# A change to a kernel

A Trainium2 kernel in raw Bass. Each change is traced through the code before it is run; then its result is given, and at the end why.

## The inputs

From the reference program:

~~~python
D_MODEL = 1024
BATCH = 1
SEQ = 256
DEPTH = 1
DEC_BATCH = 1
DEC_SEQ = 512
PAST_LEN = 128
EPS = 1e-6
NEG_INF = -1e30
N_Q_HEADS = 16
N_KV_HEADS = 4
Q_PER_KV = N_Q_HEADS // N_KV_HEADS
HEAD_DIM = 64
ATTN_WIDTH = N_Q_HEADS * HEAD_DIM
KV_WIDTH = N_KV_HEADS * HEAD_DIM
WINDOW = 128
ATTN_BLOCK = 128
ROPE_THETA = 10000.0
D_INNER = 2 * D_MODEL
SSM_HEAD_DIM = 64
N_SSM_HEADS = D_INNER // SSM_HEAD_DIM
N_SSM_GROUPS = 4
HEADS_PER_GROUP = N_SSM_HEADS // N_SSM_GROUPS
D_STATE = 128
BC_WIDTH = N_SSM_GROUPS * D_STATE
CONV_DIM = D_INNER + 2 * BC_WIDTH
CONV_W = 7
CHUNK = 128
N_EXPERT_GROUPS = 4
EXPERTS_PER_GROUP = 8
N_EXPERTS = N_EXPERT_GROUPS * EXPERTS_PER_GROUP
TOP_K = 2
D_EXPERT = 512
ROW_BLOCK = 128
PROJ_SIZES = (ATTN_WIDTH, KV_WIDTH, KV_WIDTH, D_INNER, CONV_DIM, N_SSM_HEADS, N_SSM_HEADS, D_MODEL, D_MODEL)
D_PROJ = sum(PROJ_SIZES)
kernel_name = 'hybrid_swa_ssd_hmoe_encoder'
~~~

The reference program's inputs, by name, type and shape:

~~~text
x_prompt: float32 [1, 256, 1024]
x_sample: float32 [1, 512, 1024]
norm_mix: float32 [1, 1024]
w_in: float32 [1, 1024, 8768]
q_norm: float32 [1, 64]
k_norm: float32 [1, 64]
attn_sink: float32 [1, 16]
conv_w: float32 [1, 7, 3072]
conv_b: float32 [1, 3072]
a_log_fwd: float32 [1, 32]
a_log_bwd: float32 [1, 32]
dt_bias_fwd: float32 [1, 32]
dt_bias_bwd: float32 [1, 32]
d_skip: float32 [1, 32]
ssm_norm: float32 [1, 2048]
w_out_attn: float32 [1, 1024, 1024]
w_out_ssm: float32 [1, 2048, 1024]
w_o: float32 [1, 1024, 1024]
norm_ffn: float32 [1, 1024]
w_router_group: float32 [1, 1024, 4]
b_router_group: float32 [1, 4]
w_router_expert: float32 [1, 1024, 32]
b_router_expert: float32 [1, 32]
w_gate: float32 [1, 32, 1024, 512]
w_up: float32 [1, 32, 1024, 512]
w_down: float32 [1, 32, 512, 1024]
~~~

## The kernel

This version passes the check below. Parts that the changes do not touch are left out, as marked.

~~~python
from contextlib import ExitStack
import concourse.bass as bass
import numpy as np
from concourse import mybir
F32 = mybir.dt.float32
I32 = mybir.dt.int32
F32R = mybir.dt.float32r
ALU = mybir.AluOpType
ACT = mybir.ActivationFunctionType
AX = mybir.AxisListType
P = 128
SEQS = (256, 512)
TOK = sum(SEQS)
NT = TOK // P
FIRST = (0, SEQS[0] // P)
TILES = tuple(n // P for n in SEQS)
D = 1024
KD = D // P
# ... lines 19 to 23 left out
DI = 2 * D
SG, SH, SP_ = 4, 32, 64
HPG = SH // SG
GW = HPG * SP_
# ... lines 28 to 37 left out
RAW = sum(n + 2 * PAD for n in SEQS)
CONV = RAW - 2 * PAD
POS = [t * P + (2 * PAD if t >= FIRST[1] else 0) for t in range(NT)]
NG, NE_G, NEXP = 4, 8, 32
DE = 512
KE = DE // P
CAP = 96
NBLK = -(-TOK // CAP)
NOV = (2 * TOK - 1) // CAP
ZW = D // 4
EARLY = 2
# ... lines 49 to 51 left out
RING = 3
# ... lines 53 to 56 left out
FRONT, SIDES, LAST_SIDES = 3, 9, 9
SSD_SIDES = FRONT + (SG - 1) * SIDES + LAST_SIDES
ATT_SIDES = SIDE_TILES - SSD_SIDES
ATT_PIECE = SG * GC + SSD_SIDES
OUT_PIECE = ATT_PIECE + ATT_SIDES
# ... lines 62 to 64 left out
CHUNKS, CHUNK_COLS = 6, 2 * D
# ... lines 66 to 118 left out
def open_stage(core):
    nc, own = core.nc, ExitStack()
    def sb(name, shape, dt=F32):
        return own.enter_context(nc.sbuf_tensor(name, shape, dt))
    def sem(name):
        return own.enter_context(nc.semaphore(name))
    return own, sb, sem
def passing_semaphores(core):
    core.passing = []
    def sem(name):
        core.passing.append(core.nc.alloc_semaphore(name))
        return core.passing[-1]
# ... lines 131 to 137 left out
class Pair:
    def __init__(self, sb, name, shape):
        self.high, self.low = sb(f"{name}_high", shape, F32R), sb(f"{name}_low", shape, F32R)
def products(pe, out, lhs, rhs):
    last, n = None, len(lhs)
    for k in range(n):
        for m, (a, b) in enumerate(((0, 0), (0, 1), (1, 0))):
            last = pe.matmul(out, lhs[k][a], rhs[k][b], start=(k == 0 and m == 0), stop=(k == n - 1 and m == 2))
    return last
def h_parts(core, at, width):
    return [(core.h.high[:, k, at:at + width], core.h.low[:, k, at:at + width]) for k in range(KD)]
def by_sequence(s):
    return slice(FIRST[s] * P, FIRST[s] * P + SEQS[s])
# ... lines 151 to 159 left out
def refined_root(dve, out, mean, part):
# ... lines 161 to 166 left out
    return dve.tensor_tensor(out, out, part, ALU.mult)
def front(core):
    nc = core.nc
    own, sb, _ = open_stage(core)
    sem = passing_semaphores(core)
    LOADS = ((0, 1), (1, 1), (2, 2), (4, 2))
    AHEAD = 3
    H2 = 2 * SH
    FIRST_BANK = (6, 7, 5)
    with own:
        x_all = sb("x_all", [P, NT, D])
        square = sb("norm_square", [P, D])
        mean = sb("norm_mean", [P, NT])
        rstd = sb("norm_rstd", [P, NT])
        h = [sb(f"norm_h{u}", [P, D]) for u in range(2)]
        hT = [sb(f"norm_hT{u}", [P, 4, P]) for u in range(2)]
        w_pair = Pair(sb, "w_dt", [P, KD, H2])
        raw = sb("dt_raw", [P, NT, H2])
        low = sb("dt_low", [P, NT, H2])
# ... lines 186 to 189 left out
        side = [sb(f"front_side{n}", [P, TOK]) for n in range(FRONT)]
# ... lines 191 to 196 left out
        w_high_ok, w_low_ok = sem("dt_w_high_ok"), sem("dt_w_low_ok")
        dt_mm, raw_ok, rate_ok, a_ok = sem("dt_mm"), sem("dt_raw_ok"), sem("dt_rate_ok"), sem("dt_a_ok")
        soft_ok, sums_done, exp_in_ok, exp_ok, sumT_ok, sumT_out = (
            sem("dt_soft_ok"), sem("dt_sums_done"), sem("dt_exp_in_ok"), sem("dt_exp_ok"),
            sem("dt_sumT_ok"), sem("dt_sumT_out"))
        first_mm, first_left, second_left, side_out = (
# ... lines 203 to 205 left out
        with nc.Block() as block:
            @block.sync
            def _(sp):
# ... lines 209 to 216 left out
                for n in range(FRONT):
                    sp.wait_ge(first_left, n + 1)
                    sp.wait_ge(second_left, n + 1)
                    sp.dma_start(core.projected[n * P:(n + 1) * P, :], side[n][:, :]).then_inc(side_out, 16)
                    if n == FRONT - 2:
                        sp.wait_ge(sumT_ok, 2)
# ... lines 223 to 225 left out
                sp.wait_ge(side_out, 16 * FRONT)
            @block.tensor
            def _(pe):
# ... lines 229 to 240 left out
                def steps(s):
                    if s:
                        pe.wait_ge(dtT_ok, s)
                    pe.wait_ge(w_low_ok, 1)
                    pe.wait_ge(first_low_ok, FIRST[s] + TILES[s])
                    pe.wait_ge(second_low_ok, FIRST[s] + TILES[s])
                    products(pe, core.bank[4][0:H2, 0:SEQS[s]], weights, h_parts(core, FIRST[s] * P, SEQS[s]))\
                        .then_inc(dtT_mm, 1)
                def first(n):
                    core.pieces.ready(pe, n)
                    products(pe, core.bank[FIRST_BANK[n]][:, 0:SEQS[0]], core.pieces.parts(n),
                             h_parts(core, 0, SEQS[0])).then_inc(first_mm, 1)
                def second(n):
                    products(pe, core.bank[1 + n][:, 0:SEQS[1]], core.pieces.parts(n),
                             h_parts(core, SEQS[0], SEQS[1])).then_inc(core.pieces.done, 2)
                pe.sem_inc(core.pieces.done, 2 * RING)
# ... lines 257 to 278 stand in the diff
                                     a[:, :, d * SH:(d + 1) * SH], start=True, stop=True)
# ... lines 280 to 282 left out
                for d in range(2):
                    for t in range(NT):
                        out = core.bank[6 - d][0:SH, t * P:(t + 1) * P] if t < 4 else \
# ... lines 286 to 292 stand in the diff
                act.dma_start(core.feat[:, :], core.d["features"]).then_inc(core.params_in, 16)
                act.dma_start(core.row[:, :], core.d["rows"][0:R_FFN].partition_broadcast(P)).then_inc(core.params_in, 16)
                def squares(t):
                    act.wait_ge(x_in[max(n for n, (t0, _) in enumerate(LOADS) if t0 <= t)], 16)
                    act.activation(square[:, :], x_all[:, t, :], ACT.Square, scale=D ** -0.5,
                                   accum_out=mean[:, t:t + 1]).then_inc(mean_ok, 1)
                    act.drain()
                def step_parts(s):
                    act.wait_ge(dtT_mm, s + 1)
                    act.activation(dtT[:, by_sequence(s)], core.bank[4][0:H2, 0:SEQS[s]], ACT.Copy)\
                        .then_inc(dtT_ok, 1)
                def leave_first(n):
                    act.wait_ge(first_mm, n + 1)
                    act.activation(side[n][:, by_sequence(0)], core.bank[FIRST_BANK[n]][:, 0:SEQS[0]], ACT.Copy)\
                        .then_inc(first_left, 1)
                def leave_second(n):
                    core.pieces.finished(act, n, 1)
                    act.activation(side[n][:, by_sequence(1)], core.bank[1 + n][:, 0:SEQS[1]], ACT.Copy)\
                        .then_inc(second_left, 1)
                    round_piece(act, core, n + RING)
                for t in range(AHEAD):
                    squares(t)
                for t in range(NT):
                    if t + AHEAD < NT:
                        squares(t + AHEAD)
                    for j in range(2):
                        act.wait_ge(gained, 2 * t + j + 1)
                        act.activation(core.h.high[:, 4 * j:4 * j + 4, t * P:(t + 1) * P], hT[j][:, :, :],
                                       ACT.Copy).then_inc(high_ok, 1)
                    if t == 0:
                        act.wait_ge(core.w_dt_in, 16)
# ... lines 324 to 348 stand in the diff
                pool.sem_inc(core.pieces.split, RING)
# ... lines 350 to 355 left out
                for t in range(NT):
                    if t + AHEAD < NT:
                        roots(t + AHEAD)
                    pool.wait_ge(high_ok, 2 * t + 1)
# ... lines 360 to 369 stand in the diff
                    dve.wait_ge(rstd_ok, t + 1)
# ... lines 371 to 377 left out
                for t in range(NT):
# ... lines 379 to 390 left out
                    dve.tensor_tensor(core.h.low[at], hT[1][:, :, :], core.h.high[at].bitcast(F32),
                                      ALU.subtract).then_inc(second_low_ok, 1)
                    if t == 0:
                        dve.wait_ge(w_high_ok, 1)
                        dve.tensor_tensor(w_pair.low[:, :, :], core.w_dt[:, :, :], w_pair.high[:, :, :].bitcast(F32),
                                          ALU.subtract).then_inc(w_low_ok, 1)
# ... lines 397 to 427 left out
TURN = GC + SIDES
# ... lines 429 to 449 left out
class Pieces:
    def __init__(self, core, sb):
        self.raw = [sb(f"w_raw{u}", [P, KD, P]) for u in range(RING)]
        self.pair = [Pair(sb, f"w_w{u}", [P, KD, P]) for u in range(RING)]
# ... lines 454 to 474 left out
    def finished(self, eng, n, s):
        eng.wait_ge(self.done, 2 * RING + 2 * n + s + 1)
    def multiply(self, pe, u, out, s, rhs):
        products(pe, out[:, 0:SEQS[s]], self.parts(u), rhs).then_inc(self.done, 1)
    def parts(self, u):
        return [(self.pair[u].high[:, k, :], self.pair[u].low[:, k, :]) for k in range(KD)]
# ... lines 481 to 484 left out
def lower_piece(pool, core, n):
    core.pieces.lower(pool, n, n % RING)
def tile_parts(pair, s):
    return [(pair.high[:, k, by_sequence(s)], pair.low[:, k, by_sequence(s)]) for k in range(KD)]
def ssd_groups(core):
    nc = core.nc
    own, sb, _ = open_stage(core)
    core.passed = core.passing
    sem = passing_semaphores(core)
# ... lines 494 to 505 left out
    with own:
        w = core.pieces
        raw = [sb(f"ssd_conv_in{u}", [P, RAW]) for u in range(2)]
# ... lines 509 to 517 left out
        part = sb("ssd_part", [P, GW])
        side = sb("ssd_side", [P, TOK])
# ... lines 520 to 527 left out
        diff_ok, capped, exp_ok, decay_ok, y_mm, y_ok = (
# ... lines 529 to 552 left out
        with nc.Block() as block:
            @block.sync
            def _(sp):
# ... lines 556 to 570 left out
                def store(g, t):
                    into = core.y_ssd[t * P:(t + 1) * P, bass.ds(g * GW, GW)]
# ... lines 573 to 672 left out
            def _(act):
# ... lines 674 to 689 left out
                def decay(g, t):
                    act.wait_ge(capped, NT * g + t + 1)
                    for d in range(2):
                        for e in range(HPG):
                            part = decays[t % NDEC][:, d, e, :]
# ... lines 695 to 879 left out
def attention(core):
    nc = core.nc
    own, sb, _ = open_stage(core)
    core.passed = core.passing
    sem = passing_semaphores(core)
    NQT, NQKT, NV = HQ * HD // P, NQK * HD // P, HKV * HD // P
    TILE = (*range(NQT, NQKT), *range(NQT))
# ... lines 887 to 906 left out
    with own:
        side = [sb(f"att_side{u}", [P, TOK]) for u in range(2)]
# ... lines 909 to 912 left out
        part = [buffers[:, (3 + u) * TOK:(4 + u) * TOK] for u in range(2)]
# ... lines 914 to 932 left out
        with nc.Block() as block:
            @block.sync
            def _(sp):
                rows = core.projected.rearrange("(n p) t -> p n t", p=P)
# ... lines 937 to 941 left out
                def zeros(c):
                    rows = core.y_rows[:, c * ZW:(c + 1) * ZW].rearrange("(b p) z -> p b z", p=P)
# ... lines 944 to 1157 left out
            def _(dve):
# ... lines 1159 to 1166 left out
                def rotated(i):
# ... lines 1168 to 1174 left out
                    into = raw_tile(TILE[i])
# ... lines 1176 to 1231 left out
def outputs(core):
    nc = core.nc
    own, sb, sem = open_stage(core)
    core.passed = core.passing
    NZ, OUT, NZS, NGATE = DI // P, D // P, 3, 3
# ... lines 1237 to 1240 left out
    with own:
        yb = [sb(f"ssm_yb{u}", [P, NT, P]) for u in range(2)]
        zs = [sb(f"ssm_zs{u}", [P, TOK]) for u in range(NZS)]
# ... lines 1244 to 1250 stand in the diff
        gate_in = [sem(f"out_gate_in{u}") for u in range(NGATE)]
        half_in = [sem(f"out_half_in{u}") for u in range(2)]
        attn_high_ok, attn_ok = sem("attn_high_ok"), sem("attn_ok")
        tr_mm, silu_ok, gated, high_ok, sq_ok, summed, y_ok = (
# ... lines 1255 to 1262 left out
        with nc.Block() as block:
            @block.sync
            def _(sp):
                def tile(ct):
# ... lines 1267 to 1269 left out
                    if ct >= NZS:
                        sp.wait_ge(sq_ok, ct - NZS + 1)
                        sp.wait_ge(y_ok, ct - NZS + 1)
                    sp.dma_start(zs[ct % NZS][:, :], core.projected[(Z_TILE + ct) * P:(Z_TILE + ct + 1) * P, :])\
                        .then_inc(zs_in[ct % NZS], 16)
                def load_gate(i):
                    if i >= OUT + NGATE:
                        sp.wait_ge(gates_used, i - OUT - NGATE + 1)
# ... lines 1278 to 1282 left out
                def store_half(c):
                    sp.wait_ge(evicted, OUT + c + 1)
                    sp.dma_start(core.halves[c * P:(c + 1) * P, :], half[c % 2][:, :]).then_inc(half_out[c % 2], 16)
                def load_half(c):
                    for u in range(2):
                        sp.wait_ge(half_out[u], 16 * (OUT // 2))
                    if c >= 2:
                        sp.wait_ge(evicted, 2 * OUT + c - 1)
# ... lines 1291 to 1296 left out
                for m in range(3 * OUT):
# ... lines 1298 to 1300 left out
                    if m < OUT:
                        load_gate(m + 2)
                    elif m < 2 * OUT:
                        store_half(m - OUT)
# ... lines 1305 to 1310 stand in the diff
                            load_gate(OUT + c + 2)
                            load_half(c + 2)
                    if OUT_PIECE + 2 * RING + m < ALL_PIECES:
                        load_piece(sp, core, OUT_PIECE + 2 * RING + m)
            @block.tensor
            def _(pe):
# ... lines 1317 to 1325 left out
                def project(m):
# ... lines 1327 to 1330 left out
                    pair = (attn, first, attn)[m // OUT]
                    for s in range(2):
                        if m == 0 and s == 0:
# ... lines 1334 to 1336 left out
                            last.then_inc(core.pieces.done, 1)
                        else:
                            core.pieces.multiply(pe, n % RING, core.bank[2 * (m % 2) + s], s, tile_parts(pair, s))
                for m in range(3 * OUT):
                    if m == OUT:
                        pe.wait_ge(y_ok, CUT)
                    if m == 2 * OUT:
                        pe.wait_ge(y_ok, NZ)
# ... lines 1345 to 1358 left out
            def _(act):
# ... lines 1360 to 1362 left out
                def tile(ct):
                    if ct == CUT:
                        core.pieces.finished(act, OUT_PIECE + OUT - 1, 1)
                    pair, k = y_pair(ct)
# ... lines 1367 to 1403 left out
            def _(dve):
# ... lines 1405 to 1412 left out
                def low(ct):
                    pair, k = y_pair(ct)
# ... lines 1415 to 1447 left out
                for k in range(KD):
                    dve.wait_ge(attn_high_ok, k + 1)
                    dve.tensor_tensor(attn.low[:, k, :], merged[:, k, :], attn.high[:, k, :].bitcast(F32),
                                      ALU.subtract).then_inc(attn_ok, 1)
# ... lines 1452 to 1471 left out
def mix_and_route(core):
    nc = core.nc
# ... lines 1474 to 1480 stand in the diff
        mean, rstd = sb("mix_mean", [P, NT]), sb("mix_rstd", [P, NT])
        h2 = [sb(f"mix_h2_{u}", [P, D]) for u in range(2)]
        h2T = [sb(f"mix_h2T{u}", [P, KD, P]) for u in range(2)]
# ... lines 1484 to 1492 left out
        both, before = sb("r_both", [P, NT, NEXP]), sb("r_before", [P, NT + 1, NEXP])
        ranks = sb("r_ranks", [P, 2, NT * NEXP])
        w_o_flat = wo[:, :, :].rearrange("p k n -> p (k n)")
# ... lines 1496 to 1504 stand in the diff
            sem("mix_rstd_ok"), sem("mix_h2_ok"), sem("mix_tr_mm"), sem("mix_tr_free"), sem("mix_r_mm"))
        exp_in_ok, exp_ok, both_ok, rank_mm, table_ok, table_mm, slots_ok = (
            sem(f"r_{n}") for n in ("exp_in_ok", "exp_ok", "both_ok", "rank_mm", "table_ok", "table_mm", "slots_ok"))
# ... lines 1508 to 1532 stand in the diff
            def _(pe):
# ... lines 1534 to 1545 stand in the diff
                    for j in range(2):
                        n = 2 * t + j
# ... lines 1548 to 1575 left out
                    last = pe.matmul(core.bank[5][0:CAP, 0:2 * NEXP], at_slot[:, j, :], of_expert[:, j, :],
                                     start=(j == 0), stop=(j == 2 * NT - 1))
# ... lines 1578 to 1583 stand in the diff
                        act.wait_ge(h2_out[t % 2], 32 * (t // 2))
# ... lines 1585 to 1590 stand in the diff
                        if t >= 2 and j == 0:
                            act.wait_ge(r_mm, t - 1)
# ... lines 1593 to 1600 stand in the diff
            @block.gpsimd
# ... lines 1602 to 1610 stand in the diff
                for e in range(2):
# ... lines 1612 to 1617 stand in the diff
                    for j in range(2):
                        half = x[:, t, j * 512:(j + 1) * 512]
# ... lines 1620 to 1624 left out
                    if t >= 2:
# ... lines 1626 to 1633 stand in the diff
                    n = values.shape[-1]
                    wide = [P, NT, n]
                    then(dve.tensor_tensor(cand, values, peak.unsqueeze(2).to_broadcast(wide), ALU.is_equal))
                    then(dve.tensor_tensor(cand, cand, order.unsqueeze(1).to_broadcast(wide), ALU.mult))
# ... lines 1638 to 1664 left out
                dve.tensor_tensor(ratio[:, :], e_top[:, 1, :], e_top[:, 0, :], ALU.subtract).then_inc(exp_in_ok, 1)
# ... lines 1666 to 1687 left out
                then(dve.tensor_reduce(core.rank[:, :], ranks[:, :, :].rearrange("p n (t e) -> p (n t) e", e=NEXP),
                                       AX.X, ALU.add))
                slots = [P, 2 * NT, CAP]
# ... lines 1691 to 1702 stand in the diff
def lower_early(dve, core, c):
    dve.wait_ge(core.e_high_ok, c + 1)
    dve.tensor_tensor(core.pair[c].low[:, :], core.raw[c][:, :], core.pair[c].high[:, :].bitcast(F32),
                      ALU.subtract).then_inc(core.e_low_ok, 1)
def gather_rows(pool, core, e):
    pool.indirect_dma_start(
        out=core.e_x[e % 2][:, :], out_offset=None, in_=core.h2_rows[:, :],
        in_offset=bass.IndirectOffsetOnAxis(ap=core.slot_row[:, e:e + 1], axis=0),
# ... lines 1711 to 1720 stand in the diff
    PAIRS = 4
    GATE, UP, TURN, OUT, ACT_T = 0, 2, 3, 5, 7
    def gate_up(e, c):
        return 6 * e - 2 + c
    def down(e, c, last=False):
        return 6 * e + (4 if last else 8) + c
    def slot(u, c):
        return (c + (0 if u else 2)) % PAIRS
    with own:
        pair = core.pair + [Pair(sb, f"e_w{n}", [P, CHUNK_COLS]) for n in range(EARLY, PAIRS)]
# ... lines 1731 to 1740 left out
        x_in, high_ok, low_ok, used = core.e_x_in, core.e_high_ok, core.e_low_ok, sem("e_used")
        x_tr, xh_ok, xl_ok, silu_ok, hidden_ok, h_tr, hh_ok, hl_ok, y_ok, sum_ok = (
            sem(f"e_{n}") for n in ("x_tr", "xh_ok", "xl_ok", "silu_ok", "hidden_ok", "h_tr", "hh_ok", "hl_ok", "y_ok",
                                    "sum_ok"))
        def load_next(sp, e, c, position):
            sp.wait_ge(low_ok, position + 1)
            load_chunk(sp, core, e, c)
        def round_chunk(act, n, at, c, turn):
            act.wait_ge(core.raw_in[c], 16 * turn + 16)
            if at is not None:
                act.wait_ge(used, at - PAIRS + 1)
            act.activation(pair[n].high[:, :], core.raw[c][:, :], ACT.Copy).then_inc(high_ok, 1)
        def lower_chunk(dve, n, at, c):
            dve.wait_ge(high_ok, at + 1)
            dve.tensor_tensor(pair[n].low[:, :], core.raw[c][:, :], pair[n].high[:, :].bitcast(F32),
                              ALU.subtract).then_inc(low_ok, 1)
# ... lines 1757 to 1774 left out
        def pe_expert(pe, e, u, i, first=False, last=False):
# ... lines 1776 to 1792 left out
        def pe_down(pe, e, u, n, last=False):
            pe.wait_ge(hl_ok, e + 1)
            if not (isinstance(e, int) and e == 0):
                pe.wait_ge(y_ok, e)
# ... lines 1797 to 1799 left out
        def act_rows(act, e, u):
            act.wait_ge(x_tr, e + 1)
            for j in range(2):
                act.activation(xT[u].high[:, 4 * j:4 * j + 4, :],
                               core.bank[TURN + j][:, 0:4 * CAP].rearrange("p (k r) -> p k r", k=4),
                               ACT.Copy).then_inc(xh_ok, 1)
        def act_out(act, e, u, i, last=False):
            act.wait_ge(used, down(e, 1, last) + 1)
# ... lines 1808 to 1810 left out
            last.then_inc(y_ok, 1)
        def act_expert(act, e, u, i, first=False, last=False):
# ... lines 1813 to 1817 left out
            if not first:
                for c in range(2):
                    round_chunk(act, slot(u, 4 + c), down(e - 1, c), 4 + c, e - 1)
# ... lines 1821 to 1826 stand in the diff
            act.activation(hT[u].high[:, :, :], core.bank[ACT_T][:, 0:KE * CAP].rearrange("p (k r) -> p k r", k=KE),
                           ACT.Copy).then_inc(hh_ok, 1)
# ... lines 1829 to 1831 left out
        def dve_rows(dve, e, u):
            for j in range(2):
                dve.wait_ge(xh_ok, 2 * e + j + 1)
                k = slice(4 * j, 4 * j + 4)
                dve.tensor_tensor(xT[u].low[:, k, :],
                                  core.bank[TURN + j][:, 0:4 * CAP].rearrange("p (k r) -> p k r", k=4),
                                  xT[u].high[:, k, :].bitcast(F32), ALU.subtract).then_inc(xl_ok, 1)
        def dve_expert(dve, e, u, first=False, last=False):
# ... lines 1840 to 1847 left out
            dve.scalar_tensor_tensor(hidden[u][:, :], silu[u][:, :], core.slot_weight[:, bass.ds(e, 1)],
                                     core.bank[UP][0:CAP, :], ALU.mult, ALU.mult).then_inc(hidden_ok, 1)
# ... lines 1850 to 1855 stand in the diff
            if not last:
                for c in range(2, 4):
                    lower_chunk(dve, slot(1 - u, c), gate_up(e + 1, c), c)
        def sp_expert(sp, e, first=False, ahead=2):
            if not first:
                for c in range(2):
                    load_next(sp, e, 4 + c, down(e - 1, c))
            if ahead == 2:
                for c in range(4):
                    load_next(sp, e + 2, c, gate_up(e + 1, c))
        def pool_expert(pool, e):
# ... lines 1867 to 1869 left out
            pool.wait_ge(y_ok, e + 1)
            pool.indirect_dma_start(
                out=core.y_rows[:, :], out_offset=bass.IndirectOffsetOnAxis(ap=core.slot_row[:, e:e + 1], axis=0),
                in_=y[e % 2][:, :], in_offset=None,
                bounds_check=2 * TOK - 1, oob_is_err=False).then_inc(y_out[e % 2], 16)
        def overflows(dve):
            def then(*_):
                dve.drain()
# ... lines 1878 to 1899 left out
        END = [slot(0, c) for c in range(2)]
        with nc.Block() as block:
            @block.sync
            def _(sp):
                for c in range(EARLY, 4):
                    load_next(sp, 1, c, c)
                sp_expert(sp, 0, first=True)
                sp_expert(sp, 1)
                with sp.Fori(1, LAST) as i:
# ... lines 1909 to 1915 stand in the diff
                rows = core.y_rows.rearrange("(n t p) d -> t p n d", n=2, p=P)
                for t in range(NT):
                    sp.dma_start(core.raw[t][:, :].rearrange("p (n d) -> p n d", n=2), rows[t]).then_inc(pair_in[t], 16)
# ... lines 1919 to 1934 left out
            def _(act):
# ... lines 1936 to 1938 left out
                act_expert(act, 0, 0, 0, first=True)
                act_expert(act, 1, 1, 0)
                with act.Fori(1, LAST) as i:
                    for u in range(2):
# ... lines 1943 to 1950 stand in the diff
                pool.wait_ge(core.zero_out, 16 * (D // ZW))
# ... lines 1952 to 1956 left out
            def _(dve):
# ... lines 1958 to 1963 left out
                with dve.Fori(1, LAST) as i:
                    for u in range(2):
# ... lines 1966 to 1973 stand in the diff
                        last = dve.tensor_tensor(core.x1[:, t, :], core.x1[:, t, :],
                                                 core.raw[t][:, n * D:(n + 1) * D], ALU.add)
# ... lines 1976 to 1978 left out
def overflow_blocks(core):
    nc = core.nc
    own, sb, sem = open_stage(core)
    with own:
# ... lines 1983 to 1993 left out
        rows_in, loaded, take_ok, x_mm, xt_ok, give_tr, give_ok, gate_up_mm, silu_ok, act_ok, down_mm, y_ok = (
# ... lines 1995 to 2008 left out
        with nc.Block() as block:
# ... lines 2010 to 2119 left out
            def _(act):
                def body(b):
# ... lines 2122 to 2127 left out
                    last.then_inc(y_ok, 1)
                each_block(act, body)
def build(nc, d, out_prompt, out_sample, stages=None):
    core = Core()
    core.nc, core.d = nc, d
    core.out = (out_prompt, out_sample)
# ... lines 2134 to 2138 left out
    core.x_tile = lambda t: tile_rows((d["x_prompt"], d["x_sample"]), t)
    core.out_tile = lambda t: tile_rows(core.out, t)
    core.w_in = w_in
    core.w_in_cols = lambda col, width: w_in[:, :, bass.ds(col, width)]
    w_out_ssm = d["w_out_ssm"].rearrange("o (f k p) n -> (o p) f k n", p=P, f=2)
    w_out_attn = d["w_out_attn"].rearrange("o (k p) n -> (o p) k n", p=P)
    def piece_source(n):
# ... lines 2146 to 2148 left out
        columns = slice(c * P, (c + 1) * P)
        return w_out_ssm[:, f - 1, :, columns] if f else w_out_attn[:, :, columns]
    core.piece_source = piece_source
    core.y_ssd = nc.dram_tensor("y_ssd", (TOK, DI), F32, kind="Internal").ap()
    core.h2_rows = nc.dram_tensor("h2_rows", (2 * TOK, D), F32, kind="Internal").ap()
    core.y_rows = nc.dram_tensor("y_rows", (2 * TOK, D), F32, kind="Internal").ap()
    core.projected = nc.dram_tensor("projected", (SIDE_TILES * P, TOK), F32, kind="Internal").ap()
    core.halves = nc.dram_tensor("halves", (D, TOK), F32, kind="Internal").ap()
    core.sums = [nc.dram_tensor(f"decay_sums{u}", (SH, TOK), F32, kind="Internal").ap() for u in range(2)]
    core.expert_rows = lambda name, e, k: (d[name].rearrange("o e (p k) n -> (o e) p k n", k=k)
                                           [bass.ds(e, 1), :, :, :].rearrange("e p k n -> (e p) k n"))
    core.expert_cols = lambda name, e: (d[name].rearrange("o e (k p) n -> (o e) p k n", p=P)
                                        [bass.ds(e, 1), :, :, :].rearrange("e p k n -> (e p) k n"))
# ... lines 2162 to 2169 stand in the diff
        core.counts, core.shift = sb("counts", [P, NEXP]), sb("shift", [P, NEXP])
        core.slot_row, core.slot_weight = sb("slot_row", [CAP, NEXP], I32), sb("slot_weight", [CAP, NEXP])
        core.overflow = sb("overflow", [1, NBI + 1], I32)
        core.zeros = sb("zeros", [P, ZW])
        core.zero_out = life.enter_context(nc.semaphore("zero_out"))
        core.bank = [life.enter_context(nc.psum_tensor(f"bank{n}", [P, 512], F32)) for n in range(8)]
        core.ident, core.upper, core.lower, core.strict, core.ones = (
# ... lines 2177 to 2182 stand in the diff
            with ExitStack() as mixer:
                with ExitStack() as projections:
                    core.pieces = Pieces(core, lambda *args: sb(*args, of=projections))
                    with ExitStack() as normed:
                        core.h = Pair(lambda *args: sb(*args, of=normed), "h", [P, KD, TOK])
                        scan = normed.enter_context(ExitStack())
                        steps = scan.enter_context(ExitStack())
# ... lines 2190 to 2200 left out
                        with ExitStack() as heads:
# ... lines 2202 to 2206 left out
                            core.qk = right("qk", [P, HQ * HD // P, TOK], heads)
# ... lines 2208 to 2214 stand in the diff
                core.x1 = sb("x1", [P, NT, D], of=moe)
                core.e_x = [sb(f"e_x{u}", [CAP, D], of=moe) for u in range(2)]
                core.e_x_in = [life.enter_context(nc.semaphore(f"e_x_in{u}")) for u in range(2)]
                core.e_high_ok, core.e_low_ok = (life.enter_context(nc.semaphore(f"e_{n}")) for n in ("high_ok", "low_ok"))
# ... lines 2219 to 2255 left out
~~~

## The check

Each version is built for the chip and then run in the instruction-level simulator with its race detector on. The run must end, and the outputs must be finite and agree with the reference within bounds. A version can fail by a data race, a semaphore race, a deadlock, NaN or inf, wrong values, a read of memory that it has not written, or a refusal by the build. The simulator fills memory that was never written with NaN and refuses most reads of bytes that still belong to an earlier tile.

## Change 1, to the kernel above

~~~diff
--- before.py
+++ after.py
@@ -257,22 +257,19 @@
                 pe.wait_ge(const_in, 16)
                 for t in range(NT):
                     transposes(t)
-                    if t == 2:
-                        steps(0)
-                    if t > 2:
-                        first(t - 3)
-                steps(1)
-                second(0)
+                for s in range(2):
+                    steps(s)
+                first(0)
                 for t in range(NT):
                     s = 0 if t < FIRST[1] else 1
                     pe.wait_ge(dtT_ok, s + 1)
                     last = pe.transpose(core.bank[0][:, t * H2:(t + 1) * H2], dtT[:, t * P:(t + 1) * P],
                                         core.ident[0:H2, 0:H2])
                 last.then_inc(dt_mm, 1)
-                second(1)
+                for n in range(1, FRONT):
+                    first(n)
                 pe.wait_ge(a_ok, 1)
                 pe.wait_ge(first_left, FRONT)
-                pe.wait_ge(second_left, 1)
                 tri = (core.upper, core.lower)
                 for d in range(2):
                     last = pe.matmul(core.bank[4][:, d * NT * SH:(d + 1) * NT * SH], tri[d],
@@ -286,7 +283,10 @@
                             core.bank[d][0:SH, (t - 4) * P:(t - 3) * P]
                         last = pe.matmul(out, a[:, t, d * SH:(d + 1) * SH], tri[d], start=True, stop=True)
                     last.then_inc(sums_done, 1)
-                second(2)
+                second(0)
+                pe.wait_ge(sumT_ok, 2)
+                for n in range(1, FRONT):
+                    second(n)
             @block.scalar
             def _(act):
                 act.dma_start(core.const[:, :], core.d["constants"][:, 0:C_LATE]).then_inc(const_in, 16)
@@ -324,25 +324,24 @@
                         act.activation(w_pair.high[:, :, :], core.w_dt[:, :, :], ACT.Copy).then_inc(w_high_ok, 1)
                     if 0 < t <= FRONT:
                         round_piece(act, core, t - 1)
-                    if t == NT - 2:
-                        step_parts(0)
                 act.activation(rate[:, :], core.row[:, R_ALOG:R_ALOG + H2], ACT.Exp).then_inc(rate_ok, 1)
-                for n in range(FRONT):
-                    leave_first(n)
-                step_parts(1)
-                leave_second(0)
+                for s in range(2):
+                    step_parts(s)
+                leave_first(0)
                 act.wait_ge(raw_ok, 1)
                 act.activation(low[:, :, :], low[:, :, :], ACT.Exp)
                 act.drain()
                 act.activation(low[:, :, :], low[:, :, :], ACT.Ln, bias=core.ones[:, 0:1]).then_inc(soft_ok, 1)
                 act.wait_ge(dt_ok, 1)
                 act.activation(tab["log_dt"], tab["log_dt"], ACT.Ln)
-                leave_second(1)
+                for n in range(1, FRONT):
+                    leave_first(n)
                 act.wait_ge(exp_in_ok, 1)
                 for name in ("reach", "to_end", "decay"):
                     last = act.activation(tab[name], tab[name], ACT.Exp)
                 last.then_inc(exp_ok, 1)
-                leave_second(2)
+                for n in range(FRONT):
+                    leave_second(n)
             @block.gpsimd
             def _(pool):
                 pool.memset(core.zeros[:, :], 0.0)
@@ -360,10 +359,8 @@
                     at = (slice(None), slice(0, 4), slice(t * P, (t + 1) * P))
                     pool.tensor_tensor(core.h.low[at], hT[0][:, :, :], core.h.high[at].bitcast(F32),
                                        ALU.subtract).then_inc(first_low_ok, 1)
-                    if t >= FRONT:
-                        lower_piece(pool, core, t - FRONT)
-                for n in range(FRONT):
-                    lower_piece(pool, core, n + RING)
+                for n in range(2 * FRONT):
+                    lower_piece(pool, core, n)
             @block.vector
             def _(dve):
                 def scaled(t):
@@ -1244,7 +1241,11 @@
         square, total, rstd = sb("ssm_square", [P, TOK]), sb("ssm_total", [P, TOK]), sb("ssm_rstd", [P, TOK])
         gate = [sb(f"out_gate{u}", [P, TOK]) for u in range(NGATE)]
         half = [sb(f"out_half{u}", [P, TOK]) for u in range(2)]
-        first, attn = Pair(sb, "ssm_y", [P, KD, TOK]), Pair(sb, "attn", [P, KD, TOK])
+        attn = Pair(sb, "attn", [P, KD, TOK])
+        half_way = ExitStack()
+        first = Pair(lambda name, shape, dt: core.right(name, shape, half_way, dt), "ssm_y", [P, KD, TOK])
+        half_way.close()
+        core.wo = core.right("mix_wo", [P, KD, D], core.mixer)
         merged = core.mergedT
         yb_in = [sem(f"ssm_yb_in{u}") for u in range(2)]
         zs_in = [sem(f"ssm_zs_in{u}") for u in range(NZS)]
@@ -1305,6 +1306,12 @@
                         if m == 2 * OUT - 1:
                             for c in range(2):
                                 load_half(c)
+                            sp.wait_ge(y_ok, NZ)
+                            core.pieces.finished(sp, OUT_PIECE + 2 * OUT - 1, 1)
+                            w_view = core.d["w_o"].rearrange("o (k p) n -> (o p) k n", p=P)
+                            for j in range(4):
+                                ks = slice(2 * j, 2 * j + 2)
+                                sp.dma_start(core.wo[:, ks, :], w_view[:, ks, :]).then_inc(core.wo_in[j], 16)
                     else:
                         c = m - 2 * OUT
                         if c + 2 < OUT:
@@ -1474,7 +1481,7 @@
     own, sb, sem = open_stage(core)
     NL = NG + NEXP
     with own:
-        wo = sb("mix_wo", [P, KD, D])
+        wo = core.wo
         wr = sb("mix_wr", [P, KD, NL])
         gain_ffn = sb("mix_gain", [P, D])
         x = core.x1
@@ -1496,9 +1503,13 @@
         at_slot = w_o_flat[:, 0:2 * NT * CAP].rearrange("p (j s) -> p j s", s=CAP)
         of_expert = w_o_flat[:, 2 * D:2 * D + 4 * NT * NEXP].rearrange("p (j s) -> p j s", s=2 * NEXP)
         none = sb("r_none", [CAP, NEXP])
+        w_high = [part for n in range(2) for part in (core.pair[n].high, core.pair[n].low)]
+        w_low, m_pair = core.wo_low, core.m_pair
         x_in = [sem(f"mix_x_in{t}") for t in range(NT)]
         h2_out = [sem(f"mix_h2_out{u}") for u in range(2)]
-        wo_in = [sem(f"mix_wo_in{j}") for j in range(4)]
+        wo_in = core.wo_in
+        w_high_ok, w_low_ok, m_high_ok, m_low_ok = (
+            sem(f"mix_{n}") for n in ("w_high_ok", "w_low_ok", "m_high_ok", "m_low_ok"))
         wr_in, gain_in = sem("mix_wr_in"), sem("mix_gain_in")
         mm, x1_ok, mean_ok, rstd_ok, h2_ok, tr_mm, tr_free, r_mm = (
             sem("mix_mm"), sem("mix_x1_ok"), sem("mix_mean_ok"),
@@ -1508,25 +1519,22 @@
         with nc.Block() as block:
             @block.sync
             def _(sp):
-                w_view = core.d["w_o"].rearrange("o (k p) n -> (o p) k n", p=P)
-                for j in range(4):
-                    ks = slice(2 * j, 2 * j + 2)
-                    sp.dma_start(wo[:, ks, :], w_view[:, ks, :]).then_inc(wo_in[j], 16)
                 for t in range(NT):
                     sp.dma_start(x[:, t, :], core.x_tile(t)).then_inc(x_in[t], 16)
                 sp.dma_start(gain_ffn[:, :], core.d["rows"][R_FFN:R_N].partition_broadcast(P)).then_inc(gain_in, 16)
                 sp.dma_start(wr[:, :, :], core.d["router"].rearrange("(k p) n -> p k n", p=P)).then_inc(wr_in, 16)
-                for c in range(CHUNKS):
-                    load_chunk(sp, core, 0, c)
                 for t in range(NT):
+                    if t == NT - 1:
+                        sp.wait_ge(mm, NT)
+                        for c in range(CHUNKS):
+                            load_chunk(sp, core, 0, c)
                     sp.wait_ge(h2_ok, t + 1)
                     for n in range(2):
                         at = (n * NT + t) * P
                         sp.dma_start(core.h2_rows[at:at + P, :], h2[t % 2][:, :]).then_inc(h2_out[t % 2], 16)
-                    if t >= NT - EARLY:
-                        c = t - NT + EARLY
-                        sp.wait_ge(core.e_low_ok, c + 1)
-                        load_chunk(sp, core, 1, c)
+                for c in range(EARLY):
+                    sp.wait_ge(core.e_low_ok, c + 1)
+                    load_chunk(sp, core, 1, c)
                 for u in range(2):
                     sp.wait_ge(h2_out[u], 16 * NT)
             @block.tensor
@@ -1534,12 +1542,17 @@
                 def mix(t):
                     if t >= 2:
                         pe.wait_ge(x1_ok, t - 1)
+                    pe.wait_ge(m_low_ok, t + 1)
                     for k in range(KD):
-                        if t == 0 and k % 2 == 0:
-                            pe.wait_ge(wo_in[k // 2], 16)
+                        if t == 0:
+                            pe.wait_ge(w_low_ok, k + 1)
+                        high, low = m_pair[t % 2].high[:, k, :], m_pair[t % 2].low[:, k, :]
                         for j in range(2):
-                            last = pe.matmul(core.bank[(2 * t + j) % 4][:, :], core.mergedT[:, k, t * P:(t + 1) * P],
-                                             wo[:, k, j * 512:(j + 1) * 512], start=(k == 0), stop=(k == KD - 1))
+                            out = core.bank[(2 * t + j) % 4][:, :]
+                            columns = slice(k % 2 * D + j * 512, k % 2 * D + (j + 1) * 512)
+                            pe.matmul(out, high, w_high[k // 2][:, columns], start=(k == 0), stop=False)
+                            pe.matmul(out, high, w_low[:, k, j * 512:(j + 1) * 512], start=False, stop=False)
+                            last = pe.matmul(out, low, w_high[k // 2][:, columns], start=False, stop=(k == KD - 1))
                     last.then_inc(mm, 1)
                 def route(t):
                     pe.wait_ge(h2_ok, t + 1)
@@ -1578,6 +1591,17 @@
                 last.then_inc(table_mm, 1)
             @block.scalar
             def _(act):
+                def merged_high(t):
+                    if t >= 2:
+                        act.wait_ge(mm, t - 1)
+                    act.activation(m_pair[t % 2].high[:, :, :], core.mergedT[:, :, t * P:(t + 1) * P], ACT.Copy).then_inc(m_high_ok, 1)
+                merged_high(0)
+                for k in range(KD):
+                    if k % 2 == 0:
+                        act.wait_ge(core.wo_in[k // 2], 16)
+                    act.activation(w_high[k // 2][:, k % 2 * D:(k % 2 + 1) * D], wo[:, k, :], ACT.Copy)\
+                        .then_inc(w_high_ok, 1)
+                merged_high(1)
                 for t in range(NT):
                     act.wait_ge(x1_ok, t + 1)
                     if t >= 2:
@@ -1585,6 +1609,8 @@
                     act.activation(h2[t % 2][:, :], x[:, t, :], ACT.Square, scale=D ** -0.5,
                                    accum_out=mean[:, t:t + 1]).then_inc(mean_ok, 1)
                     act.drain()
+                    if t + 2 < NT:
+                        merged_high(t + 2)
                     for j in range(2):
                         n = 2 * t + j
                         act.wait_ge(tr_mm, n + 1)
@@ -1593,8 +1619,8 @@
                         act.activation(h2T[t % 2][:, 4 * j:4 * j + 4, :],
                                        core.bank[4 + n % 2][:, :].rearrange("p (k t) -> p k t", k=4),
                                        ACT.Copy).then_inc(tr_free, 1)
-                    if t >= NT - 1 - EARLY and t < NT - 1:
-                        round_early(act, core, t - NT + 1 + EARLY)
+                for c in range(EARLY):
+                    round_early(act, core, c)
                 act.wait_ge(exp_in_ok, 1)
                 act.activation(g_exp[:, :, :], g_exp[:, :, :], ACT.Exp)
                 act.activation(ratio[:, :], ratio[:, :], ACT.Exp).then_inc(exp_ok, 1)
@@ -1602,9 +1628,17 @@
             def _(pool):
                 for u in range(2):
                     pool.memset(core.e_x[u][:, :], 0.0)
+                def merged_low(t):
+                    pool.wait_ge(m_high_ok, t + 1)
+                    pool.tensor_tensor(m_pair[t % 2].low[:, :, :], core.mergedT[:, :, t * P:(t + 1) * P],
+                                       m_pair[t % 2].high[:, :, :].bitcast(F32), ALU.subtract).then_inc(m_low_ok, 1)
+                for t in range(2):
+                    merged_low(t)
                 for t in range(NT):
                     pool.wait_ge(mean_ok, t + 1)
                     rsqrt(core, pool, rstd[:, t:t + 1], mean[:, t:t + 1]).then_inc(rstd_ok, 1)
+                    if t + 2 < NT:
+                        merged_low(t + 2)
                 for u in range(2):
                     pool.wait_ge(h2_out[u], 16 * NT)
                 pool.wait_ge(slots_ok, 1)
@@ -1612,6 +1646,11 @@
                     gather_rows(pool, core, e)
             @block.vector
             def _(dve):
+                for k in range(KD):
+                    dve.wait_ge(w_high_ok, k + 1)
+                    dve.tensor_tensor(w_low[:, k, :], wo[:, k, :],
+                                      w_high[k // 2][:, k % 2 * D:(k % 2 + 1) * D].bitcast(F32),
+                                      ALU.subtract).then_inc(w_low_ok, 1)
                 for t in range(NT):
                     dve.wait_ge(mm, t + 1)
                     dve.wait_ge(x_in[t], 16)
@@ -1626,8 +1665,6 @@
                         dve.wait_ge(tr_mm, 2 * t - 2)
                     dve.scalar_tensor_tensor(h2[t % 2][:, :], x[:, t, :], rstd[:, t:t + 1],
                                              gain_ffn[:, :], ALU.mult, ALU.mult).then_inc(h2_ok, 1)
-                    if t >= NT - 1 - EARLY and t < NT - 1:
-                        lower_early(dve, core, t - NT + 1 + EARLY)
                 def then(*_):
                     dve.drain()
                 def pick(out, values, peak, order, cand, best):
@@ -1691,12 +1728,16 @@
                 dve.tensor_tensor(at_slot[:, :, :], core.const[:, C_SLOT:C_SLOT + CAP].unsqueeze(1).to_broadcast(slots),
                                   core.rank[:, :].unsqueeze(2).to_broadcast(slots), ALU.is_equal).then_inc(table_ok, 1)
                 dve.tensor_copy(core.counts[:, :], core.bank[7][:, NT * NEXP:(NT + 1) * NEXP])
+                lower_early(dve, core, 0)
                 dve.wait_ge(table_mm, 1)
                 token = core.bank[5][0:CAP, 0:NEXP]
                 then(dve.tensor_scalar(none[:, :], token, 0.0, NO_ROW, ALU.is_equal, ALU.mult))
                 dve.scalar_tensor_tensor(core.slot_row[:, :], token, -1.0, none[:, :],
                                          ALU.add, ALU.add).then_inc(slots_ok, 1)
-                then(dve.tensor_copy(core.slot_weight[:, :], core.bank[5][0:CAP, NEXP:2 * NEXP]))
+                dve.tensor_copy(core.slot_weight[:, :], core.bank[5][0:CAP, NEXP:2 * NEXP])
+                for c in range(1, EARLY):
+                    lower_early(dve, core, c)
+                dve.drain()
 def round_early(act, core, c):
     act.wait_ge(core.raw_in[c], 16)
     act.activation(core.pair[c].high[:, :], core.raw[c][:, :], ACT.Copy).then_inc(core.e_high_ok, 1)
@@ -1711,10 +1752,11 @@
         bounds_check=2 * TOK - 1, oob_is_err=False).then_inc(core.e_x_in[e % 2], 16)
 def weight_chunks(sb):
     return [sb(f"e_raw{c}", [P, CHUNK_COLS]) for c in range(CHUNKS)]
-def load_chunk(sp, core, e, c):
+def load_chunk(sp, core, e, c, into=None):
+    into = c if into is None else into
     name, k = (("w_gate", KD), ("w_up", KD), ("w_down", KE))[c // 2]
     rows = core.expert_rows(name, e, k)[:, (c % 2) * (k // 2):(c % 2 + 1) * (k // 2), :]
-    sp.dma_start(core.raw[c][:, :].rearrange("p (k n) -> p k n", k=k // 2), rows).then_inc(core.raw_in[c], 16)
+    sp.dma_start(core.raw[into][:, :].rearrange("p (k n) -> p k n", k=k // 2), rows).then_inc(core.raw_in[into], 16)
 def experts(core):
     nc = core.nc
     own, sb, sem = open_stage(core)
@@ -1821,6 +1863,9 @@
             if not last:
                 for c in range(2):
                     round_chunk(act, slot(1 - u, c), gate_up(e + 1, c), c, e + 1)
+            if last:
+                for c in range(2):
+                    round_chunk(act, END[c], down(e, c, True), c, NEXP)
             if not first:
                 act_out(act, e - 1, 1 - u, i - (1 - u))
             act.wait_ge(h_tr, e + 1)
@@ -1850,6 +1895,9 @@
             if not last:
                 for c in range(2):
                     lower_chunk(dve, slot(1 - u, c), gate_up(e + 1, c), c)
+            else:
+                for c in range(2):
+                    lower_chunk(dve, END[c], down(e, c, True), c)
             dve.wait_ge(hh_ok, e + 1)
             dve.tensor_tensor(hT[u].low[:, :, :], core.bank[ACT_T][:, 0:KE * CAP].rearrange("p (k r) -> p k r", k=KE),
                               hT[u].high[:, :, :].bitcast(F32), ALU.subtract).then_inc(hl_ok, 1)
@@ -1909,7 +1957,9 @@
                     for u in range(2):
                         sp_expert(sp, 2 * i + u)
                 sp_expert(sp, NEXP - 2, ahead=1)
-                sp_expert(sp, NEXP - 1, ahead=0)
+                for c in range(2):
+                    sp.wait_ge(low_ok, gate_up(NEXP - 1, c) + 1)
+                    load_chunk(sp, core, NEXP - 1, 4 + c, into=c)
                 sp.wait_ge(low_ok, 6 * NEXP)
                 for u in range(2):
                     sp.wait_ge(y_out[u], 16 * (NEXP // 2))
@@ -1943,8 +1993,6 @@
                         act_expert(act, 2 * i + u, u, i)
                 act_expert(act, NEXP - 2, 0, LAST)
                 act_expert(act, NEXP - 1, 1, LAST, last=True)
-                for c in range(2):
-                    round_chunk(act, END[c], down(NEXP - 1, c, True), 4 + c, NEXP - 1)
                 act_out(act, NEXP - 1, 1, LAST, last=True)
             @block.gpsimd
             def _(pool):
@@ -1966,8 +2014,6 @@
                         dve_expert(dve, 2 * i + u, u)
                 dve_expert(dve, NEXP - 2, 0)
                 dve_expert(dve, NEXP - 1, 1, last=True)
-                for c in range(2):
-                    lower_chunk(dve, END[c], down(NEXP - 1, c, True), 4 + c)
                 for t in range(NT):
                     dve.wait_ge(pair_in[t], 16)
                     for n in range(2):
@@ -2162,8 +2208,8 @@
     with ExitStack() as life:
         def sb(name, shape, dt=F32, of=life):
             return of.enter_context(nc.sbuf_tensor(name, shape, dt))
-        def right(name, shape, of):
-            return of.enter_context(nc.sbuf_tensor(name, shape, F32, side="right"))
+        def right(name, shape, of, dt=F32):
+            return of.enter_context(nc.sbuf_tensor(name, shape, dt, side="right"))
         core.const, core.feat, core.row = sb("const", [P, C_LATE]), sb("feat", [P, P_N]), sb("row", [P, R_FFN])
         core.rank, core.weight = sb("rank", [P, 2 * NT]), sb("weight", [P, 2 * NT])
         core.takes = sb("takes", [P, 2, NT, NEXP])
@@ -2177,6 +2223,7 @@
             core.const[:, c:c + P] for c in (C_ID, C_UP, C_LO, C_SU, C_ONE))
         core.piece_sems = ([life.enter_context(nc.semaphore(f"piece_loaded{u}")) for u in range(RING)],
                            *(life.enter_context(nc.semaphore(f"piece_{n}")) for n in ("rounded", "split", "done")))
+        core.wo_in = [life.enter_context(nc.semaphore(f"wo_in{j}")) for j in range(4)]
         core.params_in = life.enter_context(nc.semaphore("params_in"))
         core.w_dt_in = life.enter_context(nc.semaphore("w_dt_in"))
         with ExitStack() as moe:
@@ -2208,7 +2255,11 @@
                             core.k_both = right("k_both", [P, HKV, TOK], heads)
                             core.v = right("v", [P, NT, HKV * HD], heads)
                             attention(core)
+                    core.right, core.mixer = right, mixer
                     outputs(core)
+                with ExitStack() as mixed:
+                    core.wo_low = sb("mix_wo_low", [P, KD, D], F32R, of=mixed)
+                    core.m_pair = [Pair(lambda *args: sb(*args, of=mixed), f"mix_m{u}", [P, KD, P]) for u in range(2)]
                 core.raw = weight_chunks(lambda *args: sb(*args, of=moe))
                 core.raw_in = [life.enter_context(nc.semaphore(f"e_raw_in{c}")) for c in range(CHUNKS)]
                 core.pair = [Pair(lambda *args: sb(*args, of=moe), f"e_w{n}", [P, CHUNK_COLS]) for n in range(EARLY)]
~~~

### Trace

1. Hunks in order.
- PE in `front`: `steps(0)`, `steps(1)` and `first(0)` come after all transposes; `first(1..2)` after the dt transposes; `wait_ge(second_left, 1)` is removed; `second(0)` comes after the sums, then `wait_ge(sumT_ok, 2)`, then `second(1)` and `second(2)`. Banks 0, 1-3, 4, 5-7.
- ACT in `front`: the same reordering of `step_parts`, `leave_first` and `leave_second`; all three `leave_second` are last.
- Pool in `front`: `lower_piece` 0..5 after the token loop.
- `outputs`: `first` moves to the right side and is released at once; `core.wo` takes that place; its load is issued by SP at m = 15.
- `mix_and_route`: w_o and mergedT are split into high and low; `w_high` lies in `core.pair`, with `wo_low` and `m_pair`; four new semaphores; chunk loads wait for `mm`.
- Early rounding and lowering move later.
- `load_chunk` gains `into`; the last expert's down chunks go to raw[0..1].
- `build`: `right` takes a dtype, `core.wo_in`, the `mixed` stack before `raw`.

2. PE order in `front` by hand. After the transposes, `steps(0)` writes bank 4. `steps(1)` waits for `dtT_ok` 1, which `step_parts(0)` gives after reading bank 4. `first(0)` writes bank 6. Bank 0 takes the dt transposes once `dtT_ok` is 1 and then 2. `first(1)` writes bank 7 and `first(2)` bank 5. Then come `a_ok` and `first_left` 3. Banks 6 and 5 have therefore been evacuated before the sums reuse them, and the bank 4 sums follow `dtT_ok` 2.

3. Can this order hang? ACT does both `step_parts`, `leave_first(0)`, then waits for `raw_ok`, which needs `dt_mm`; PE reaches that without any other ACT step. `first(1)` needs piece 1 lowered. ACT rounded it at t = 2 and Pool lowers it after its loop. Pool's pieces 3..5 need roundings from `leave_second`, but nothing printed on PE needs pieces 3..5 in this stage. `first_left` 3 follows `dt_ok`; the DVE lines that give it are left out. No cycle appears in the printed lines.

4. The removed wait `second_left, 1` guarded something. Which bank? `second(n)` writes `core.bank[1 + n][:, 0:SEQS[1]]`, so `second(0)` writes bank 1, columns 0..511, all partitions. The sums loop writes `core.bank[6 - d]` for t < 4 and `core.bank[d][0:SH, (t - 4) * P:(t - 3) * P]` otherwise. With d = 0 and t = 4, 5 that is bank 0, columns 0..255. With d = 1 it is bank 1, columns 0..255, partitions 0..31. Formerly `second(0)` ran first and its evacuation was awaited before the sums took bank 1.

5. In the new order the d = 1 sums are written to bank 1 and the last matmul increments `sums_done`. The next PE instruction is `second(0)`. Its body is one `products` call with no wait; it does not even call `pieces.ready`. Its first matmul has start=True and lands on bank 1, columns 0..511. The wait `pe.wait_ge(sumT_ok, 2)` stands after it and guards only banks 2 and 3.

6. Is the reader of the sums ordered before that write by some other path? The sums must leave PSUM through VectorE or ScalarE, since the Trainium skill's PSUM page says that DMA cannot reach PSUM. The copying lines are left out, but SP awaits `sumT_ok` 2, the name covers both directions, and the copy of d = 1 can start only once `sums_done` has announced the sums. PE takes no semaphore between that increment and `second(0)`. PE's earlier waits (`a_ok`, `first_left`) all precede the sum matmuls, so they cannot order a read of their results. The read of bank 1, partitions 0..31, and the matmul writes into the same bytes are unordered. They are also a bank collision: the PSUM page counts a TensorE write against another engine's access to the same bank and quadrant as an error, and it asks for semaphores by bank.

7. Could the race be harmless because the matmul starts late? Its operands, piece 0 and h, were ready before `first(0)` finished, so the write follows the sums at once. The copy needs a semaphore hop and two directions of work. Overwritten sums would also give wrong decay values.

8. `second(1)` and `second(2)` write banks 2 and 3 after `sumT_ok` 2. `leave_second(0)` waits for `done` and reads bank 1 afterwards. These add nothing new.

9. `core.wo` against `first`: `first` is 48 KiB, `wo` 32 KiB at the place just released. SP awaits `y_ok` NZ and `finished(sp, OUT_PIECE + 2 * OUT - 1, 1)`, PE's last use of `first` (m = 15). PE's m ≥ 16 uses `attn`. Those two waits close it.

10. `mixed` under `raw`: `wo_low` 32 KiB plus `m_pair` 16 KiB equals six chunks of 8 KiB. The chunk loads wait for `mm` 6, after the last mix matmul. `w_high` in `core.pair` is overwritten by `round_early` only after `raw_in`, hence after `mm` as well. `m_pair` for t ≥ 2 is rewritten after `mm` t - 1, and Pool follows through `m_high_ok`. Pool's tensors are all in SBUF, so they are legal.

11. Mix loop at t = 2: ACT reaches `merged_high(2)` after `x1_ok` 1 and its statistic for t = 0, waits for `mm` 1, and Pool lowers it after its root for t = 0. PE's t = 2 gets `m_low_ok` 3. No cycle is seen.

12. Last expert: raw[0] receives 32 loads plus one, so `raw_in[0]` reaches 528 = 16·32 + 16, as `round_chunk(..., c, NEXP)` asks. `used` must reach 187 and 188, which gate and up of expert 31 (indices 184..187) provide. SP reloads raw[c] after `low_ok` 185 + c. Counts agree.

13. Weighing: the rest of the change holds in its printed lines. The one fault lies in the first stage. `second(0)` overwrites bank 1 while the d = 1 sums there still have to be read, and `sumT_ok` is awaited one call too late. It is unordered on every schedule, so the race detector should report it before any value comparison. The forecast is a data race on PSUM bank 1.

Verdict before the run: it fails with a data race (chance of passing: 4 in 100).

### Result

The version failed with a data race.

~~~text
PsumBankConflict: PSUM bank conflict (core 0): DVE READ(bank1) and the earlier PE WRITE(bank1) both use PSUM bank 1, partitions 0-31, and nothing orders them: the earlier instruction is PE instruction #193 and engine DVE is only synchronized with PE instructions through #189.
Prior Instruction I-311 :  PE Matmult out=[dt.float32@bank1_set:[[512, 128], [1, 512]]] in=[dt.float32r@h_high_set+1024:[[6144, 128], [1, 512]], dt.float32r@w_w0_high_set+128:[[1024, 128], [1, 128]]] start_tensor_calc=False stop_tensor_calc=False tile_size=(128, 128) tile_position=(0, 0) 
Current Instruction I-617 : DVE TensorCopy out=[dt.float32@dt_sumT_set+1280:[[1536, 32], [1, 256]]] in=[dt.float32@bank1_set:[[512, 32], [1, 256]]]  update:S[dt_sumT_ok]++1
~~~

## Trying a fix

Steps 5 and 6 found this fault. The message's I-311, PE #193, is the matmul of `second(0)` into bank 1; I-617 is the DVE copy of bank 1 that increments `dt_sumT_ok`. DVE is synchronized with PE only through #189. `sumT_ok` 2 must be awaited before `second(0)`.

~~~diff
--- before.py
+++ after.py
@@ -284,7 +284,6 @@
                         last = pe.matmul(out, a[:, t, d * SH:(d + 1) * SH], tri[d], start=True, stop=True)
                     last.then_inc(sums_done, 1)
-                second(0)
                 pe.wait_ge(sumT_ok, 2)
-                for n in range(1, FRONT):
+                for n in range(FRONT):
                     second(n)
             @block.scalar
~~~

The reported copy ends at element 1280 + 256 = 1536, the end of `dt_sumT`, so it is likely the second increment, and PE then writes bank 1 after it. The copies need the sums, not `second(0)`, and ACT reaches `leave_second` only after its other steps, so no cycle appears. No count or space changes. The main risk is a fault in the later stages, the w_o split or the last expert, whose printed counts agree. Chance of passing: 82 in 100.

The patched version passed the check.

The run confirms that awaiting `sumT_ok` 2 before `second(0)` ends the conflict, and nothing further showed; the patched version was not run on a chip. The patch cures the fault. It gives up the overlap of `second(0)` with the copies of the sums. Another place to mend is the old order, with `second(0)` ahead of the sums and a wait on `second_left`. That the reported copy gives the second increment rests on left-out lines.

## Why change 1 failed

Sums that another engine must still read from a PSUM bank may be overwritten by a later matmul group only after PE is ordered after that read, by the reader's semaphore or through a chain of other waits. PE's own queue order does not wait for that reader. Before the change `second(0)` ran ahead of the sums, and `pe.wait_ge(second_left, 1)` held the sums until bank 1 had been emptied.

The results on a chip could be harmed too: the PSUM page of the Trainium skill says that a TensorE write and a VectorE read on one bank and quadrant at once raise `PSUM_COLLISION` and return wrong data, and a matmul that lands first replaces the sums.

The trace in hindsight. Steps 4 to 6 decided it. The run settles the reader that step 6 had to infer from left-out lines: DVE.

Recounted: 187 and 188 for `used`, 528 for `raw_in`, 48 KiB and 32 KiB in step 9, and 32 + 16 = 6·8 KiB in step 10 all hold. Steps 3 and 6 rested partly on left-out DVE lines. The first run stopped in `front`, but the patched version carries the later hunks unchanged and passed, so no fault appeared there under the check, in line with steps 9 to 12. Step 8 holds for the patched version as well, which leaves the banks as they were.

To carry over. When matmul groups are reordered over fixed PSUM banks and a wait is removed, list for each bank the last reader before each new write, and check that PE is ordered after that read before the write, by the reader's semaphore or through a chain of other waits, and that the wait does not stand one call after it.
